# Scheduling of the softmax exponent, reciprocal and normalise steps in the MLA attention block loop on ScalarE and VectorE

A Trainium2 kernel in raw Bass, reviewed for correctness before it was run.

## The reference

~~~python
import jax, jax.numpy as jnp
from jax import lax
import numpy as np
import math
D_MODEL = 1024
BATCH = 1
SEQ = 512
DEPTH = 2
N_A_LAYERS = DEPTH // 2
N_B_LAYERS = DEPTH - N_A_LAYERS
CONV_WIDTH = 3
D_FF = 2816
N_HEADS = 8
QK_NOPE_DIM = 128
QK_ROPE_DIM = 64
V_HEAD_DIM = 128
Q_LORA_RANK = 512
KV_LORA_RANK = 256
ROPE_THETA = 10000.0
RMS_EPS = 1e-6
Q_BLOCK = 128
def rms_norm(x, g):
    xf = x.astype(jnp.float32)
    y = xf * lax.rsqrt(jnp.mean(xf * xf, axis=-1, keepdims=True) + RMS_EPS)
    return (y * g.astype(jnp.float32)).astype(x.dtype)
def causal_dwconv(x, w):
    c = x.shape[-1]
    return lax.conv_general_dilated(
        x, w[:, None, :].astype(x.dtype), window_strides=(1,),
        padding=((CONV_WIDTH - 1, 0),), dimension_numbers=("NWC", "WIO", "NWC"),
        feature_group_count=c)
def rope_tables(seq, dtype):
    inv = 1.0 / (ROPE_THETA ** (jnp.arange(0, QK_ROPE_DIM, 2, dtype=jnp.float32) / QK_ROPE_DIM))
    ang = jnp.arange(seq, dtype=jnp.float32)[:, None] * inv[None, :]
    return jnp.cos(ang).astype(dtype), jnp.sin(ang).astype(dtype)
def apply_rope(x, cos, sin):
    x1, x2 = jnp.split(x, 2, axis=-1)
    return jnp.concatenate([x1 * cos - x2 * sin, x1 * sin + x2 * cos], axis=-1)
def short_conv_mixer(x_n, w_in, conv_w, w_out):
    b, c, h = jnp.split(x_n @ w_in, 3, axis=-1)
    return (b * causal_dwconv(c * h, conv_w)) @ w_out
def conv_ffn(x_n, w_up, conv_w, w_down):
    g, u = jnp.split(causal_dwconv(x_n @ w_up, conv_w), 2, axis=-1)
    return (jax.nn.silu(g) * u) @ w_down
def shared_latent_kv(h, kv_in_norm, w_dkv, kv_norm, w_ukv, cos, sin):
    bsz, seq, _ = h.shape
    ckv = rms_norm(h, kv_in_norm) @ w_dkv
    c_kv, k_rope = ckv[..., :KV_LORA_RANK], ckv[..., KV_LORA_RANK:]
    k_rope = apply_rope(k_rope, cos, sin)
    kv = (rms_norm(c_kv, kv_norm) @ w_ukv).reshape(bsz, seq, N_HEADS, QK_NOPE_DIM + V_HEAD_DIM)
    return kv[..., :QK_NOPE_DIM], kv[..., QK_NOPE_DIM:], k_rope
def mla_attention(x_n, w_dq, q_norm, w_uq, w_o, k_nope, v, k_rope, cos, sin):
    bsz, seq, _ = x_n.shape
    q = (rms_norm(x_n @ w_dq, q_norm) @ w_uq).reshape(bsz, seq, N_HEADS, QK_NOPE_DIM + QK_ROPE_DIM)
    q_nope = q[..., :QK_NOPE_DIM]
    q_rope = apply_rope(q[..., QK_NOPE_DIM:], cos[:, None, :], sin[:, None, :])
    n_blk = seq // Q_BLOCK
    def to_blocks(t):
        return jnp.moveaxis(t.reshape(bsz, n_blk, Q_BLOCK, *t.shape[2:]), 1, 0)
    k_pos = jnp.arange(seq)
    scale = (QK_NOPE_DIM + QK_ROPE_DIM) ** -0.5
    def attend_block(args):
        qn, qr, blk = args
        s = (jnp.einsum('bqhd,bkhd->bhqk', qn, k_nope)
             + jnp.einsum('bqhr,bkr->bhqk', qr, k_rope)).astype(jnp.float32) * scale
        q_pos = blk * Q_BLOCK + jnp.arange(Q_BLOCK)
        s = jnp.where(k_pos[None, :] <= q_pos[:, None], s, -jnp.inf)
        p = jax.nn.softmax(s, axis=-1).astype(v.dtype)
        return jnp.einsum('bhqk,bkhd->bqhd', p, v)
    o = lax.map(attend_block, (to_blocks(q_nope), to_blocks(q_rope), jnp.arange(n_blk)))
    o = jnp.moveaxis(o, 0, 1).reshape(bsz, seq, N_HEADS * V_HEAD_DIM)
    return o @ w_o
def first_inputs(seed: int = 0) -> dict:
    key = jax.random.key(seed)
    ks = jax.random.split(key, 24)
    f32 = jnp.float32
    def w(k, shape, fan_in):
        return jax.random.normal(k, shape, f32) * (fan_in ** -0.5)
    def gain(k, shape):
        return 1.0 + 0.02 * jax.random.normal(k, shape, f32)
    return {
        "x": jax.random.normal(ks[0], (BATCH, SEQ, D_MODEL), f32),
        "a_mix_norm": gain(ks[1], (N_A_LAYERS, D_MODEL)),
        "a_w_in": w(ks[2], (N_A_LAYERS, D_MODEL, 3 * D_MODEL), D_MODEL),
        "a_conv": w(ks[3], (N_A_LAYERS, CONV_WIDTH, D_MODEL), CONV_WIDTH),
        "a_w_out": w(ks[4], (N_A_LAYERS, D_MODEL, D_MODEL), D_MODEL),
        "b_mix_norm": gain(ks[5], (N_B_LAYERS, D_MODEL)),
        "b_w_dq": w(ks[6], (N_B_LAYERS, D_MODEL, Q_LORA_RANK), D_MODEL),
        "b_q_norm": gain(ks[7], (N_B_LAYERS, Q_LORA_RANK)),
        "b_w_uq": w(ks[8], (N_B_LAYERS, Q_LORA_RANK, N_HEADS * (QK_NOPE_DIM + QK_ROPE_DIM)), Q_LORA_RANK),
        "b_w_o": w(ks[9], (N_B_LAYERS, N_HEADS * V_HEAD_DIM, D_MODEL), N_HEADS * V_HEAD_DIM),
        "kv_in_norm": gain(ks[10], (D_MODEL,)),
        "w_dkv": w(ks[11], (D_MODEL, KV_LORA_RANK + QK_ROPE_DIM), D_MODEL),
        "kv_norm": gain(ks[12], (KV_LORA_RANK,)),
        "w_ukv": w(ks[13], (KV_LORA_RANK, N_HEADS * (QK_NOPE_DIM + V_HEAD_DIM)), KV_LORA_RANK),
        "ffn_norm": gain(ks[14], (DEPTH, D_MODEL)),
        "ffn_w_up": w(ks[15], (DEPTH, D_MODEL, 2 * D_FF), D_MODEL),
        "ffn_conv": w(ks[16], (DEPTH, CONV_WIDTH, 2 * D_FF), CONV_WIDTH),
        "ffn_w_down": w(ks[17], (DEPTH, D_FF, D_MODEL), D_FF),
        "final_norm": gain(ks[18], (D_MODEL,)),
    }
def first_block(x, a_mix_norm, a_w_in, a_conv, a_w_out, b_mix_norm, b_w_dq, b_q_norm, b_w_uq, b_w_o,
              kv_in_norm, w_dkv, kv_norm, w_ukv, ffn_norm, ffn_w_up, ffn_conv, ffn_w_down, final_norm):
    cos, sin = rope_tables(x.shape[1], x.dtype)
    h = x
    shared = None
    for layer in range(DEPTH):
        if layer < N_A_LAYERS:
            h = h + short_conv_mixer(rms_norm(h, a_mix_norm[layer]), a_w_in[layer],
                                     a_conv[layer], a_w_out[layer])
        else:
            j = layer - N_A_LAYERS
            k_nope, v, k_rope = shared
            h = h + mla_attention(rms_norm(h, b_mix_norm[j]), b_w_dq[j], b_q_norm[j], b_w_uq[j],
                                  b_w_o[j], k_nope, v, k_rope, cos, sin)
        h = h + conv_ffn(rms_norm(h, ffn_norm[layer]), ffn_w_up[layer], ffn_conv[layer], ffn_w_down[layer])
        if layer == N_A_LAYERS - 1:
            shared = shared_latent_kv(h, kv_in_norm, w_dkv, kv_norm, w_ukv, cos, sin)
    return rms_norm(h, final_norm)
DEPTH_2 = 1
HEAD_DIM = 64
A_GROUPS = 4
A_WIDTH = A_GROUPS * HEAD_DIM
CHUNK = 128
B_HEADS = 6
B_WIDTH = B_HEADS * HEAD_DIM
DIL_PAIRS = ((128, 1), (512, 4), (2048, 16))
C_HEADS_PER_GROUP = 2
C_GROUPS = len(DIL_PAIRS)
C_HEADS = C_GROUPS * C_HEADS_PER_GROUP
C_WIDTH = C_HEADS * HEAD_DIM
C_DILATIONS = tuple(d for (w, d) in DIL_PAIRS for _ in range(C_HEADS_PER_GROUP))
N_OFFSETS = DIL_PAIRS[0][0] // DIL_PAIRS[0][1] + 1
MIX_WIDTH = A_WIDTH + B_WIDTH + C_WIDTH
IN_WIDTH = 2 * A_WIDTH + 3 * B_WIDTH + 3 * C_WIDTH
EPS = 1e-6
N_MOD = 6
def _rmsnorm(x, g):
    x32 = x.astype(jnp.float32)
    y = x32 * lax.rsqrt(jnp.mean(x32 * x32, axis=-1, keepdims=True) + EPS)
    return (y * g.astype(jnp.float32)).astype(x.dtype)
def _rope_tables(positions):
    inv_freq = ROPE_THETA ** (-jnp.arange(0, HEAD_DIM, 2, dtype=jnp.float32) / HEAD_DIM)
    ang = positions.astype(jnp.float32)[..., None] * inv_freq
    return jnp.cos(ang)[:, :, None, :], jnp.sin(ang)[:, :, None, :]
def _rope(x, cos, sin):
    x32 = x.astype(jnp.float32)
    x1, x2 = jnp.split(x32, 2, axis=-1)
    return jnp.concatenate([x1 * cos - x2 * sin, x2 * cos + x1 * sin], axis=-1).astype(x.dtype)
def _spatial_gating(u, v, g_sgu, w_sp, b_sp):
    bsz, seq, _ = u.shape
    n_chunks = seq // CHUNK
    u = jax.nn.gelu(u)
    v = jax.nn.gelu(v).reshape(bsz, n_chunks, CHUNK, A_GROUPS, HEAD_DIM)
    v = _rmsnorm(v, g_sgu.reshape(A_GROUPS, HEAD_DIM))
    causal = jnp.tril(jnp.ones((CHUNK, CHUNK), dtype=bool))
    w_causal = jnp.where(causal[None], w_sp, 0.0).astype(v.dtype)
    mixed = jnp.einsum('gts,bnsgc->bntgc', w_causal, v) + b_sp.T[:, :, None].astype(v.dtype)
    return u * mixed.reshape(bsz, seq, A_WIDTH)
def _stick_breaking(q, k, v):
    bsz, seq, n_heads, dh = q.shape
    n_blocks = seq // Q_BLOCK
    scale = dh ** -0.5
    k_pos = jnp.arange(seq)
    q_blocks = q.reshape(bsz, n_blocks, Q_BLOCK, n_heads, dh).transpose(1, 0, 2, 3, 4)
    def one_block(args):
        q_blk, blk = args
        q_pos = blk * Q_BLOCK + jnp.arange(Q_BLOCK)
        before = (k_pos[None, :] < q_pos[:, None])[None, None]
        z = jnp.einsum('bqhd,bkhd->bhqk', q_blk, k).astype(jnp.float32) * scale
        log_beta = jax.nn.log_sigmoid(z)
        log_stay = jnp.where(before, jax.nn.log_sigmoid(-z), 0.0)
        tail = lax.cumsum(log_stay, axis=3, reverse=True) - log_stay
        weight = jnp.where(before, jnp.exp(log_beta + tail), 0.0)
        return jnp.einsum('bhqk,bkhd->bqhd', weight.astype(v.dtype), v)
    out = lax.map(one_block, (q_blocks, jnp.arange(n_blocks)))
    return out.transpose(1, 0, 2, 3, 4).reshape(bsz, seq, n_heads * dh)
def _dilated_window(q, k, v):
    bsz, seq, n_heads, dh = q.shape
    n_blocks = seq // Q_BLOCK
    scale = dh ** -0.5
    dil = jnp.array(C_DILATIONS, dtype=jnp.int32)
    offsets = jnp.arange(N_OFFSETS, dtype=jnp.int32)
    head_idx = jnp.arange(n_heads)[None, None, :]
    q_blocks = q.reshape(bsz, n_blocks, Q_BLOCK, n_heads, dh).transpose(1, 0, 2, 3, 4)
    def one_block(args):
        q_blk, blk = args
        q_pos = blk * Q_BLOCK + jnp.arange(Q_BLOCK, dtype=jnp.int32)
        idx = q_pos[:, None, None] - offsets[None, :, None] * dil[None, None, :]
        valid = idx >= 0
        idx = jnp.maximum(idx, 0)
        k_g = k[:, idx, head_idx, :]
        v_g = v[:, idx, head_idx, :]
        z = jnp.einsum('bqhd,bqmhd->bqhm', q_blk, k_g).astype(jnp.float32) * scale
        z = jnp.where(valid.transpose(0, 2, 1)[None], z, -jnp.inf)
        z_max = jnp.max(z, axis=-1, keepdims=True)
        p = jnp.exp(z - z_max)
        denom = jnp.sum(p, axis=-1)
        o = jnp.einsum('bqhm,bqmhd->bqhd', p.astype(v.dtype), v_g) / denom[..., None]
        return o.astype(q.dtype), z_max[..., 0] + jnp.log(denom)
    o, lse = lax.map(one_block, (q_blocks, jnp.arange(n_blocks)))
    o = o.transpose(1, 0, 2, 3, 4).reshape(bsz, seq, C_GROUPS, C_HEADS_PER_GROUP, dh)
    lse = lse.transpose(1, 0, 2, 3).reshape(bsz, seq, C_GROUPS, C_HEADS_PER_GROUP)
    alpha = jax.nn.softmax(lse, axis=2)
    return (o * alpha[..., None].astype(o.dtype)).reshape(bsz, seq, n_heads * dh)
def _causal_dwconv(h, w, b):
    seq = h.shape[1]
    hp = jnp.pad(h, ((0, 0), (CONV_WIDTH - 1, 0), (0, 0)))
    out = b.astype(h.dtype)
    for i in range(CONV_WIDTH):
        out = out + w[i].astype(h.dtype) * hp[:, i:i + seq]
    return out
def second_inputs(seed: int = 0) -> dict:
    key = jax.random.key(seed)
    ks = jax.random.split(key, 17)
    f32 = jnp.float32
    def nrm(k, shape, s):
        return jax.random.normal(k, shape, f32) * s
    x = nrm(ks[0], (BATCH, SEQ, D_MODEL), 1.0)
    c = nrm(ks[1], (BATCH, D_MODEL), 1.0)
    offset = jax.random.randint(ks[2], (BATCH, 1), 0, 1024, dtype=jnp.int32)
    positions = jnp.arange(SEQ, dtype=jnp.int32)[None, :] + offset
    w_ada = nrm(ks[3], (DEPTH_2, D_MODEL, N_MOD * D_MODEL), 0.2 * D_MODEL ** -0.5)
    b_ada = nrm(ks[4], (DEPTH_2, N_MOD * D_MODEL), 0.02)
    g_mix = 1.0 + nrm(ks[5], (DEPTH_2, D_MODEL), 0.05)
    w_in = nrm(ks[6], (DEPTH_2, D_MODEL, IN_WIDTH), D_MODEL ** -0.5)
    g_sgu = 1.0 + nrm(ks[7], (DEPTH_2, A_WIDTH), 0.05)
    w_sp = nrm(ks[8], (DEPTH_2, A_GROUPS, CHUNK, CHUNK), CHUNK ** -0.5)
    b_sp = 1.0 + nrm(ks[9], (DEPTH_2, A_GROUPS, CHUNK), 0.1)
    w_out = nrm(ks[10], (DEPTH_2, MIX_WIDTH, D_MODEL), MIX_WIDTH ** -0.5)
    g_ffn = 1.0 + nrm(ks[11], (DEPTH_2, D_MODEL), 0.05)
    w_up = nrm(ks[12], (DEPTH_2, D_MODEL, 2 * D_FF), D_MODEL ** -0.5)
    conv_w = nrm(ks[13], (DEPTH_2, CONV_WIDTH, 2 * D_FF), CONV_WIDTH ** -0.5)
    conv_b = nrm(ks[14], (DEPTH_2, 2 * D_FF), 0.02)
    w_down = nrm(ks[15], (DEPTH_2, D_FF, D_MODEL), D_FF ** -0.5)
    g_final = 1.0 + nrm(ks[16], (D_MODEL,), 0.05)
    return {'x': x, 'c': c, 'positions': positions, 'w_ada': w_ada, 'b_ada': b_ada,
            'g_mix': g_mix, 'w_in': w_in, 'g_sgu': g_sgu, 'w_sp': w_sp, 'b_sp': b_sp,
            'w_out': w_out, 'g_ffn': g_ffn, 'w_up': w_up, 'conv_w': conv_w,
            'conv_b': conv_b, 'w_down': w_down, 'g_final': g_final}
def second_block(x, c, positions, w_ada, b_ada, g_mix, w_in, g_sgu, w_sp, b_sp, w_out,
              g_ffn, w_up, conv_w, conv_b, w_down, g_final):
    bsz, seq, _ = x.shape
    cos, sin = _rope_tables(positions)
    splits = np.cumsum([A_WIDTH, A_WIDTH, B_WIDTH, B_WIDTH, B_WIDTH, C_WIDTH, C_WIDTH]).tolist()
    c_act = jax.nn.silu(c)
    for l in range(DEPTH_2):
        mod = (c_act @ w_ada[l] + b_ada[l])[:, None, :]
        shift1, scale1, gate1, shift2, scale2, gate2 = jnp.split(mod, N_MOD, axis=-1)
        h = _rmsnorm(x, g_mix[l]) * (1.0 + scale1) + shift1
        proj = h @ w_in[l]
        a_u, a_v, b_q, b_k, b_v, c_q, c_k, c_v = jnp.split(proj, splits, axis=-1)
        y_a = _spatial_gating(a_u, a_v, g_sgu[l], w_sp[l], b_sp[l])
        y_b = _stick_breaking(b_q.reshape(bsz, seq, B_HEADS, HEAD_DIM),
                              b_k.reshape(bsz, seq, B_HEADS, HEAD_DIM),
                              b_v.reshape(bsz, seq, B_HEADS, HEAD_DIM))
        y_c = _dilated_window(_rope(c_q.reshape(bsz, seq, C_HEADS, HEAD_DIM), cos, sin),
                              _rope(c_k.reshape(bsz, seq, C_HEADS, HEAD_DIM), cos, sin),
                              c_v.reshape(bsz, seq, C_HEADS, HEAD_DIM))
        y = jnp.concatenate([y_a, y_b, y_c], axis=-1) @ w_out[l]
        x = x + (1.0 + gate1) * y
        h = _rmsnorm(x, g_ffn[l]) * (1.0 + scale2) + shift2
        up = _causal_dwconv(h @ w_up[l], conv_w[l], conv_b[l])
        gate, val = jnp.split(up, 2, axis=-1)
        x = x + (1.0 + gate2) * ((jax.nn.silu(gate) * val) @ w_down[l])
    return _rmsnorm(x, g_final)
def setup_inputs(seed=0):
    out = dict(first_inputs(seed))
    for name, value in second_inputs(seed + 1).items():
        if name != "x":
            out[name + "_2"] = value
    return out
def reference(
    x, a_mix_norm, a_w_in, a_conv, a_w_out, b_mix_norm, b_w_dq, b_q_norm, b_w_uq, b_w_o,
    kv_in_norm, w_dkv, kv_norm, w_ukv, ffn_norm, ffn_w_up, ffn_conv, ffn_w_down, final_norm,
    c_2, positions_2, w_ada_2, b_ada_2, g_mix_2, w_in_2, g_sgu_2, w_sp_2, b_sp_2, w_out_2,
    g_ffn_2, w_up_2, conv_w_2, conv_b_2, w_down_2, g_final_2,
):
    x = first_block(
        x, a_mix_norm, a_w_in, a_conv, a_w_out, b_mix_norm, b_w_dq, b_q_norm, b_w_uq, b_w_o,
        kv_in_norm, w_dkv, kv_norm, w_ukv, ffn_norm, ffn_w_up, ffn_conv, ffn_w_down, final_norm,
    )
    return second_block(
        x, c_2, positions_2, w_ada_2, b_ada_2, g_mix_2, w_in_2, g_sgu_2, w_sp_2, b_sp_2,
        w_out_2, g_ffn_2, w_up_2, conv_w_2, conv_b_2, w_down_2, g_final_2,
    )
_drawn_inputs = setup_inputs
def setup_inputs(seed=0):
    import zlib
    import numpy as np
    out = dict(_drawn_inputs(seed))
    spreads = {}
    factors = {'b_mix_norm': 8.0,
     'b_q_norm': 8.0,
     'kv_in_norm': 8.0,
     'kv_norm': 8.0,
     'ffn_norm': 2.939,
     'g_sgu_2': 5.374,
     'conv_b_2': 4.281,
     'b_sp_2': 2.811}
    for name, (base, spread) in spreads.items():
        noise = np.random.default_rng([zlib.crc32(name.encode()), seed]).standard_normal(out[name].shape)
        drawn = base * np.exp(spread * noise) if base else spread * noise
        out[name] = __import__('jax').numpy.asarray(drawn.astype(out[name].dtype))
    for name, factor in factors.items():
        out[name] = (out[name] * factor).astype(out[name].dtype)
    return out
~~~

## The kernel before

This version passed the check below.

Parts that the change does not touch are left out, as marked.

~~~python
from contextlib import ExitStack
import numpy as np
import concourse.bass as bass
from concourse import mybir
F32 = mybir.dt.float32
F32R = mybir.dt.float32r
I32 = mybir.dt.int32
BF16 = mybir.dt.bfloat16
ACT = mybir.ActivationFunctionType
ALU = mybir.AluOpType
AX_X = mybir.AxisListType.X
P = 128
D = 1024
KD = D // P
S = 512
D_FF = 2816
FF = D_FF // P
HEADS = 8
NOPE, ROPE, VD = 128, 64, 128
Q_LORA, KV_LORA = 512, 256
KQ, KKV = Q_LORA // P, KV_LORA // P
THETA = 10000.0
EPS = 1e-6
MLA_SCALE = float((NOPE + ROPE) ** -0.5)
HD = 64
A_W, B_W, C_W = 256, 384, 384
GROUPS = A_W // HD
B_HEADS = B_W // HD
QK_SCALE = HD ** -0.5
N_OFFSETS = 129
NEG = -1.0e30
BLK = 8
TILE = BLK * P
RAW = 4
SPL = 2
ADA = 6
CONV = 3
# ... lines 38 to 56 left out
PHASES = (
# ... lines 58 to 75 left out
def build(nc, w_tiles, ada_tiles, c_in, x_in, vec_in, const_in, rope_in, mask1_in, mask2_in, gsgu_in, wsp_in, pos_in, out):
    T0, M0, DONE_T, DONE_M = schedule()
    NT = len(DONE_T)
    V = vec_layout()
    C = const_layout()
    ctx = ExitStack()
    with ctx:
        def sb(name, shape, dt=F32, stack=ctx):
            return stack.enter_context(nc.sbuf_tensor(name, shape, dt))
        def sem(name):
            return ctx.enter_context(nc.semaphore(name))
        X = sb("X", [P, KD, S])
        XH = sb("XH", [P, KD, S], F32R)
        XL = sb("XL", [P, KD, S], F32R)
        raw = sb("raw", [P, RAW, TILE])
        WH = [sb(f"WH{i}", [P, TILE], F32R) for i in range(SPL)]
        WL = [sb(f"WL{i}", [P, TILE], F32R) for i in range(SPL)]
# ... lines 93 to 99 left out
        SQ = sb("SQ", [P, 2, S])
        AT = sb("AT", [P, 2, S])
        RA = sb("RA", [P, S])
        RB = sb("RB", [P, S])
# ... lines 104 to 110 left out
        CV = sb("CV", [P, KD, S], F32, st)
        MH = sb("MH", [P, KD, S], F32R, st)
        ML = sb("ML", [P, KD, S], F32R, st)
# ... lines 114 to 117 left out
        HH = sb("HH", [P, FF, S], F32R, st)
        HL = sb("HL", [P, FF, S], F32R, st)
        TG = sb("TG", [P, S + 2], F32, st)
        TU = sb("TU", [P, S + 2], F32, st)
        CG = sb("CG", [P, S], F32, st)
        CU = sb("CU", [P, S], F32, st)
        st.close()
        st = ExitStack()
        QXH = sb("QXH", [P, KD, S], F32R, st)
        QXL = sb("QXL", [P, KD, S], F32R, st)
        st.close()
        st = ExitStack()
        KN = sb("KN", [P, HEADS, S], F32, st)
        VT = sb("VT", [P, HEADS, S], F32, st)
        KR = sb("KR", [P, S], F32, st)
        QN = sb("QN", [P, HEADS, S], F32, st)
        QR = sb("QR", [P, HEADS // 2, S], F32, st)
        stat = sb("stat", [P, 4, 4 * HEADS], F32, st)
        st2 = ExitStack()
        CL = sb("CL", [P, KKV, S], F32, st2)
        CLH = sb("CLH", [P, KKV, S], F32R, st2)
        CLL = sb("CLL", [P, KKV, S], F32R, st2)
        QL = sb("QL", [P, KQ, S], F32, st2)
        st2.close()
        OH = sb("OH", [P, HEADS, S], F32R, st)
        OL = sb("OL", [P, HEADS, S], F32R, st)
        st.close()
        st = ExitStack()
        FT = sb("FT", [P, 12, S], F32, st)
        BV = sb("BV", [P, 4, B_W], F32, st)
        CV0 = sb("CV0", [P, 4, P], F32, st)
        CV12 = sb("CV12", [P, 4, 2 * P], F32, st)
        WS = sb("WS", [P, GROUPS, P], F32, st)
# ... lines 151 to 154 left out
        YA = sb("YA", [P, 4, A_W], F32, st2)
        st2.close()
        ZC = [sb(f"ZC{i}", [P, S + 2 * P], F32, st) for i in range(2)]
        PC = [sb("PC0", [P, S + 2 * P], F32, st)]
        cstat = sb("cstat", [P, 4, 8], F32, st)
        st2 = ExitStack()
        U = sb("U", [P, 4, A_W], F32, st2)
        VV = sb("VV", [P, 4, A_W], F32, st2)
        VN = sb("VN", [P, 4, A_W], F32, st2)
# ... lines 164 to 166 left out
        ZB = [sb(f"ZB{i}", [P, S], F32, st2) for i in range(6)]
        EB = [sb(f"EB{i}", [P, S], F32, st2) for i in range(3)]
        SP = sb("SP", [P, 8, S], F32, st2)
        WT = [sb(f"WT{i}", [P, S], F32, st2) for i in range(3)]
# ... lines 171 to 173 left out
        PCT = [sb(f"PCT{i}", [P, S + 2 * P], F32, st2) for i in range(2)]
        st2.close()
        st.close()
        MB = (AT[:, 0, :], SQ[:, 0, :], AT[:, 1, :], SQ[:, 1, :])
        PB = [SQ[:, 0, :], SQ[:, 1, :], RA[:, :], RB[:, :]]
        SB = (4, 5, 2, 3)
        ps = [ctx.enter_context(nc.psum_tensor(f"ps{i}", [P, S], F32)) for i in range(8)]
        MIXED = (ps[7], ps[4])
# ... lines 182 to 222 left out
        s_s = sem("s_s")
        s_mx = sem("s_mx")
        s_p = sem("s_p")
        s_rs = sem("s_rs")
        s_pn = sem("s_pn")
        s_pt = sem("s_pt")
        s_ptc = sem("s_ptc")
        s_pv = sem("s_pv")
# ... lines 231 to 271 left out
        ADA_AT = ((0, 1), (2,), (3, 4), (5,))
        NORM_CHUNKS = [KD, KD, KD, KKV, KQ, KD, KD, KD, KD]
# ... lines 274 to 277 left out
        RB_AT = {n: i for i, n in enumerate((N_A, N_F0, N_KV, N_LK, N_F1))}
        XLP0 = {E_M2: 0, E_F2: KD // 2}
        NB_KV, NB_Q, NB_M2, NB_F2 = 0, KKV, KKV + KQ, KKV + KQ + KD
        AUX_V, AUX_2 = 0, HEADS
        N_TOK = 2 * (A_W // P) + C_W // P + B_W // P
        AUX_YA = AUX_2 + N_TOK
        BLOCKS_A = 4 * HEADS
        STEPS_B = []
# ... lines 286 to 290 left out
        BLOCKS_B = len(STEPS_B)
        BESIDE = 6
        KEYS_AT = N_TOK + 2 * (B_W // P)
        BANK_R = (5, 6)
        BANK_B = (7, 3, 2)
        def z_bank(b):
            return 4 if b < BESIDE + 2 else (4, 0, 1)[b % 3]
        BANKS_Z, BANKS_T, BANK_C = ((0, 1), (4, 3)), (5, 6), (7, 2)
        def before_b(b):
            return max((c for c in range(b) if (STEPS_B[c][0] - STEPS_B[b][0]) % 2 == 0), default=None)
        PAIR_END = [max(b for b, (h, kb) in enumerate(STEPS_B) if h // 2 == c) for c in range(B_HEADS // 2)]
# ... lines 302 to 397 left out
        def _(act):
# ... lines 399 to 407 left out
            def hi(t, i=0, per=0):
                slot = t % RAW
                act.wait_ge(s_raw[slot], i * (16 * per // RAW) + 16 * (t // RAW + 1))
                nc.scalar.activation(WH[t % SPL][:, :], raw[:, slot, :], ACT.Copy).then_inc(s_hi, 1)
            def ahead(t, i=0, per=0):
                if not isinstance(i, int) or t + i * per + SPL < NT:
# ... lines 414 to 420 left out
            def token_root(n, dim=D):
                act.wait_ge(s_ssum, n + 1 + (n > N_FIN))
                nc.scalar.activation(nt[:, 2, :], ps[4][:, 0:4], ACT.Sqrt, bias=epsc[:, :], scale=1.0 / dim)\
                    .then_inc(s_root, 1)
            def root(n, dim, dst):
                act.wait_ge(s_ssum, n + 1)
                nc.scalar.activation(dst[:, :], ps[4][:, :], ACT.Sqrt, bias=epsc[:, :], scale=1.0 / dim)\
                    .then_inc(s_root, 1)
            def residual(phase, tiles_per_m, gname, n, second=False):
                per = 4 * tiles_per_m
                def body(i):
                    for k in range(4):
# ... lines 433 to 438 left out
                        if gname:
                            nc.scalar.activation(at(XH, m), at(X, m), ACT.Copy, scale=vcol(gname, m))\
                                .then_inc(s_xh, 1)
                        nc.scalar.activation(SQ[:, k % 2, :], at(X, m), ACT.Square).then_inc(s_sq, 1)
                        if second:
                            act.wait_ge(s_acc2, m + 1)
                            apart()
                            nc.scalar.activation(AT[:, k % 2, :], at(X, m), ACT.Square, scale=vcol("final", m))\
                                .then_inc(s_sq2, 1)
                repeat(act, KD // 4, body, peel=KD // 4 if phase == PHASES[-1][0] else 0)
            def up(f, phase, bias):
                def body(i):
                    for j in range(2):
# ... lines 452 to 454 left out
                        apart()
                        nc.scalar.activation(CG[:, :], CG[:, :], ACT.Silu, bias=vcol("conv_b", jj) if bias else 0.0)\
                            .then_inc(s_sg, 1)
                        ahead(t + 1, i, 4)
                        act.wait_ge(s_h, jj + (FF * f + 1))
                        apart()
                        nc.scalar.activation(at(HH, jj), CU[:, :], ACT.Copy).then_inc(s_hh, 1)
                repeat(act, FF // 2, body)
            hi(0)
            act.wait_ge(s_in["vec"], 16)
            for m in range(KD):
                if m % 2 == 0:
                    act.wait_ge(s_in[f"x{m // 2}"], 16)
                nc.scalar.activation(XH[:, m, :], X[:, m, :], ACT.Copy, scale=vcol("a_mix", m)).then_inc(s_xh, 1)
                if m == 3:
                    hi(1)
            for m in range(KD):
                if m >= 2:
                    act.wait_ge(s_acc, m - 1)
                nc.scalar.activation(SQ[:, m % 2, :], X[:, m, :], ACT.Square).then_inc(s_sq, 1)
                if m == 4:
                    ahead(T0["A_CH"])
            act.wait_ge(s_set, 1)
            def a_ch(i):
                for k in range(4):
                    if isinstance(i, int) and k == 2:
                        act.wait_ge(s_in["c"], 16)
                        nc.scalar.activation(crow[:, :], crow[:, :], ACT.Silu).then_inc(s_cact, 1)
                        root(N_A, D, rb)
                    if not isinstance(i, int) or k > 0:
                        ahead(T0["A_CH"] + k, i, 4)
            repeat(act, 4, a_ch, peel=1)
            def a_b(i):
                for k in range(4):
                    ahead(T0["A_B"] + k, i, 4)
                    act.wait_ge(s_y, i * 4 + (k + 1))
                    apart()
                    nc.scalar.activation(at(MH, i * 4 + k), CU[:, :], ACT.Copy).then_inc(s_yh, 1)
            repeat(act, 2, a_b)
            residual("A_OUT", 1, "ffn_norm0", N_F0)
            root(N_F0, D, rb)
            up(0, "UP0", False)
            residual("DN0", 3, "kv_in", N_KV)
            ahead(T0["DKV"])
            root(N_KV, D, rb)
            for m in range(KD):
                nc.scalar.activation(QXH[:, m, :], X[:, m, :], ACT.Copy, scale=vcol("b_mix", m)).then_inc(s_xh, 1)
                if m % 4 == 3:
                    ahead(T0["DKV"] + 1 + m // 4)
            for k in range(KKV):
                act.wait_ge(s_ev, M0["DKV"] + k + 1)
                square(N_LK, k, k, CL[:, k, :])
            ahead(T0["DQ"])
            root(N_LK, KV_LORA, rbl)
            ahead(T0["DQ"] + 1)
            for m in range(KKV):
                act.wait_ge(s_nb, NB_KV + m + 1)
                nc.scalar.activation(CLH[:, m, :], CL[:, m, :], ACT.Copy, scale=vcol("kv_norm", m)).then_inc(s_lh, 1)
            for k in range(KQ):
                if k > 1:
                    ahead(T0["DQ"] + k)
                act.wait_ge(s_ev, M0["DQ"] + k + 1)
                square(N_LQ, k, k, QL[:, k, :])
            ahead(T0["UKV"])
            token_root(N_LQ, Q_LORA)
            def take_v(h):
                act.wait_ge(s_aux, AUX_V + h + 1)
                nc.scalar.activation(VT[:, h, :], ps[5 + (AUX_V + h) % 2][:, :], ACT.Copy).then_inc(s_auxev, 1)
            take_v(0)
            take_v(1)
            ahead(T0["UKV"] + 1)
            for k in range(2, 4):
                take_v(2 * k - 2)
                take_v(2 * k - 1)
                if k == 2:
                    for m in range(KQ):
                        act.wait_ge(s_nb, NB_Q + m + 1)
                        nc.scalar.activation(XH[:, m, :], QL[:, m, :], ACT.Copy, scale=vcol("q_norm", m))\
                            .then_inc(s_lh, 1)
                ahead(T0["UKV"] + k)
            take_v(6)
            take_v(7)
            for k in range(6):
                ahead(T0["UQ"] + k)
            def head_hi(h):
                act.wait_ge(s_pv, 4 * h + 4)
                nc.scalar.activation(OH[:, h, :], ps[h % 2][:, :], ACT.Copy).then_inc(s_oh, 1)
            for a in range(BLOCKS_A + 1):
                if a < BLOCKS_A:
                    L = (a % 4 + 1) * P
                    if a >= 4:
                        act.wait_ge(s_pt, a - 3)
                    act.wait_ge(s_mx, a + 1)
                    nc.scalar.activation(PB[a % 4][:, 0:L], ps[SB[a % 4]][:, 0:L], ACT.Exp,
                                         bias=stat[:, 1, a:a + 1], scale=MLA_SCALE,
                                         accum_out=stat[:, 2, a:a + 1]).then_inc(s_p, 1)
                b = a - 1
                if b >= 0:
                    L = (b % 4 + 1) * P
                    act.wait_ge(s_rs, b + 1)
                    nc.scalar.activation(PB[b % 4][:, 0:L], PB[b % 4][:, 0:L], ACT.Copy,
                                         scale=stat[:, 3, b:b + 1]).then_inc(s_pn, 1)
                if a % 4 == 0 and a >= 8:
                    head_hi(a // 4 - 2)
            head_hi(HEADS - 1)
            residual("WO", 1, "ffn_norm1", N_F1)
            root(N_F1, D, rb)
            up(1, "UP1", False)
            residual("DN1", 3, None, N_FIN, second=True)
            act.dma_start(MK1[:, :, :], mask1_in).then_inc(s_in["mask"], 16)
            act.dma_start(MK2[:, :], mask2_in).then_inc(s_in["mask"], 16)
            act.dma_start(WS[:, :, :], wsp_in).then_inc(s_in["wsp"], 16)
            act.dma_start(posi[:, :], pos_in).then_inc(s_in["pos"], 16)
            act.wait_ge(s_ms, 1)
            nc.scalar.activation(nt[:, 2:4, :], nt[:, 0:2, :], ACT.Sqrt).then_inc(s_root, 1)
            def modulated(nb0, shift):
                for m in range(KD):
                    act.wait_ge(s_nb, nb0 + m + 1)
                    b = mod[:, shift * KD + m:shift * KD + m + 1]
                    if m % 2 == 0:
                        nc.scalar.activation(XH[:, m, :], MB[m % 4], ACT.Identity, bias=b).then_inc(s_xh, 1)
                    else:
                        ch.link(nc.scalar.activation(MB[m % 4], MB[m % 4], ACT.Identity, bias=b))
                        nc.scalar.activation(XH[:, m, :], MB[m % 4], ACT.Copy).then_inc(s_xh, 1)
            modulated(NB_M2, 0)
            def weight(b):
                N = S - STEPS_B[b][1] * P
                if b >= 3:
                    act.wait_ge(s_bo, b - 2)
                act.wait_ge(s_wa, b + 1)
                nc.scalar.activation(WT[b % 3][:, 0:N], ZB[b % 6][:, 0:N], ACT.Exp).then_inc(s_w, 1)
            def pair_hi(c):
                act.wait_ge(s_bo, PAIR_END[c] + 1)
                nc.scalar.activation(XH[:, 2 + c, :], ps[BANK_B[c]][:, :], ACT.Copy).then_inc(s_y2h, 1)
            def stick(b):
                if b < BLOCKS_B:
                    N = S - STEPS_B[b][1] * P
                    if b >= 3:
                        act.wait_ge(s_sp, b - 2)
                    act.wait_ge(s_zb, b + 1)
                    E = EB[b % 3][:, 0:N]
                    ch.link(nc.scalar.activation(E, ZB[b % 6][:, 0:N], ACT.Abs))
                    ch.link(nc.scalar.activation(E, E, ACT.Exp, scale=-1.0))
                    nc.scalar.activation(E, E, ACT.Ln, bias=1.0).then_inc(s_ln, 1)
                if b >= 4:
                    weight(b - 4)
                if b - 6 in PAIR_END[:-1]:
                    pair_hi(PAIR_END.index(b - 6))
            for k in range(22):
                ahead(T0["IN2"] + k)
                if k == 6:
                    act.wait_ge(s_arg, 1)
                    nc.scalar.activation(sin_t[:, :], RA[:, :], ACT.Sin, scale=vcol("sin_sign", 0)).then_inc(s_trig, 1)
                    act.wait_ge(s_arg, 2)
                    nc.scalar.activation(cos_t[:, :], RB[:, :], ACT.Sin).then_inc(s_trig, 1)
                if k == 7:
                    act.wait_ge(s_auxev, AUX_2 + 4)
                    nc.scalar.activation(VV[:, :, :], VV[:, :, :], ACT.Gelu_apprx_tanh).then_inc(s_gelu, 1)
                    nc.scalar.activation(U[:, :, :], U[:, :, :], ACT.Gelu_apprx_tanh).then_inc(s_gelu, 1)
                if k == 9:
                    act.wait_ge(s_vs, 1)
                    nc.scalar.activation(vst[:, 1, :], vst[:, 0, :], ACT.Sqrt, bias=epsc[:, :], scale=1.0 / HD)\
                        .then_inc(s_vr, 1)
                if k == KEYS_AT:
                    nc.scalar.preload_act_table_set("natural_log_exp_and_others")
                if k >= KEYS_AT:
                    stick(k - KEYS_AT)
            def class_hi(r):
                act.wait_ge(s_co, 2 * r + 2)
                nc.scalar.activation(XH[:, 5:8, r::4],
                                     ps[BANK_C[r % 2]][:, 0:3 * P].rearrange("p (c q) -> p c q", c=3),
                                     ACT.Copy).then_inc(s_y2h, 1)
            def window_exp(u):
                if u >= 3:
                    act.wait_ge(s_ct, u - 2)
                act.wait_ge(s_cm, u + 1)
                nc.scalar.activation(PC[u % 3][:, :], ZC[u % 2][:, :], ACT.Exp, bias=cstat[:, 1, u:u + 1],
                                     accum_out=cstat[:, 2, u:u + 1]).then_inc(s_cp, 1)
            def window_norm(u):
                act.wait_ge(s_crs, u + 1)
                nc.scalar.activation(PC[u % 3][:, :], PC[u % 3][:, :], ACT.Copy, scale=cstat[:, 3, u:u + 1])\
                    .then_inc(s_cn, 1)
            for b in range(BESIDE, BLOCKS_B + 4):
                stick(b)
                if b == BESIDE + 1:
                    for c in range(A_W // P):
                        act.wait_ge(s_aux, AUX_YA + c + 1)
                        nc.scalar.activation(XH[:, c, :], ps[2 + c][:, :], ACT.Copy).then_inc(s_y2h, 1)
                if b == BLOCKS_B + 1:
                    window_exp(0)
# ... lines 645 to 661 left out
        def _(dve):
# ... lines 663 to 673 left out
            def inverse(n, dst):
                dve.wait_ge(s_root, n + 1)
                v.reciprocal(dst[:, :], dst[:, :]).then_inc(s_rb, 1)
                dve.wait_ge(s_rb, RB_AT[n] + 1)
                ch.link(v.memset(acc[:, :], 0.0))
# ... lines 679 to 711 left out
            def up(f, phase, deferred):
                w = f"ffn_conv{f}"
                zero_pads()
                def body(i):
                    for j in range(2):
                        jj = i * 2 + j
                        for half, (pad, dst) in enumerate(((TG, CG), (TU, CU))):
                            M = M0[phase] + 2 * j + half
# ... lines 720 to 747 left out
            def adaln(i, q):
# ... lines 749 to 751 left out
                w = ada[:, q, :]
                v.scalar_tensor_tensor(w, w, 1.0, crow[:, :], ALU.mult, ALU.mult, accum_out=dst).then_inc(s_ada, 1)
            dve.wait_ge(s_cact, 1)
            def a_ch(i):
                for k in range(2):
                    for half, dst in enumerate((CG, CU)):
                        M = M0["A_CH"] + 2 * k + half
# ... lines 759 to 799 left out
            def token_inverse(n):
                dve.wait_ge(s_root, n + 1)
                ch.link(v.reciprocal(nt[:, 4, :], nt[:, 2, :]))
                spread(RA, nt[:, 4, :])
            def to_aux(aux, M):
# ... lines 805 to 808 left out
            ropes = [0]
            def rope(M, dst, scale=1.0, by=None):
                if ropes[0]:
                    dve.wait_ge(s_qk, ropes[0])
# ... lines 813 to 819 left out
                for row in range(0, P, 32):
                    other = row ^ 32
                    ch.step(v.scalar_tensor_tensor(RB[row:row + 32, :], x[other:other + 32, :], scale,
                                                   sin_t[other:other + 32, :], ALU.mult, ALU.mult))
                if by is not None:
                    ch.wait()
                ins = v.scalar_tensor_tensor(RA[:, :], x[:, :], scale, cos_t[:, :], ALU.mult, ALU.mult)
                if by is None:
                    ins.then_inc(s_ev, 1)
                    dve.wait_ge(s_ev, M + 1)
                    ch.wait()
                else:
                    ch.link(ins)
                v.tensor_tensor(dst, RA[:, :], RB[:, :], ALU.add).then_inc(s_qk, 1)
            def take(aux, dst, src=None):
                dve.wait_ge(s_aux, aux + 1)
                v.tensor_copy(dst, ps[5 + aux % 2][:, :] if src is None else src(ps[5 + aux % 2]))\
                    .then_inc(s_auxev, 1)
            for m in range(KD):
                lo_half(QXH[:, m, :], QXL[:, m, :], X[:, m, :], vcol("b_mix", m), (s_xh, KD * E_Q + m + 1), s_xl)
            for k in range(KKV):
                product(M0["DKV"] + k)
                v.tensor_tensor(CL[:, k, :], ps[(M0["DKV"] + k) % 4][:, :], rb[:, :], ALU.mult).then_inc(s_ev, 1)
                add_square(N_LK, k, k)
            dve.wait_ge(s_in["rope"], 32)
            rope(M0["DKV"] + KKV, KR[:, :], by=rb)
            inverse(N_LK, rbl)
            for m in range(KKV):
                v.tensor_tensor(CL[:, m, :], CL[:, m, :], rbl[:, :], ALU.mult).then_inc(s_nb, 1)
            for m in range(KKV):
                lo_half(CLH[:, m, :], CLL[:, m, :], CL[:, m, :], vcol("kv_norm", m), (s_lh, m + 1), s_ll)
            for k in range(KQ):
                product(M0["DQ"] + k)
                v.tensor_tensor(QL[:, k, :], ps[(M0["DQ"] + k) % 4][:, :], rb[:, :], ALU.mult).then_inc(s_ev, 1)
                add_square(N_LQ, k, k)
            for t in range(HEADS // 2):
                for g in range(2):
                    h, M = 2 * t + g, M0["UKV"] + 4 * t + 2 * g
                    product(M)
                    v.tensor_copy(KN[:, h, :], ps[M % 4][:, :]).then_inc(s_ev, 1)
                    to_aux(AUX_V + h, M + 1)
                if t == 0:
                    dve.wait_ge(s_qk, 1)
                    token_inverse(N_LQ)
                    ch.link(v.memset(acc[:, :], 0.0))
                if t == 1:
                    dve.wait_ge(s_bc, 1)
                    for m in range(KQ):
                        v.tensor_tensor(QL[:, m, :], QL[:, m, :], ps[4][:, :], ALU.mult).then_inc(s_nb, 1)
                if t == 2:
                    for m in range(KQ):
                        lo_half(XH[:, m, :], XL[:, m, :], QL[:, m, :], vcol("q_norm", m), (s_lh, KKV + m + 1), s_ll)
            for p in range(HEADS // 2):
                rope(M0["UQ"] + p, QR[:, p, :])
            for h in range(HEADS):
                M = M0["UQ"] + HEADS // 2 + h
                product(M)
                v.tensor_copy(QN[:, h, :], ps[M % 4][:, :]).then_inc(s_ev, 1)
            dve.wait_ge(s_in["const"], 16)
            v.tensor_copy(mask16[:, 0, :], cc("ident")).then_inc(s_m16, 1)
            v.tensor_copy(mask16[:, 1, :], cc("causal_neg")).then_inc(s_m16, 1)
            v.tensor_copy(mask16[:, 2, :], cc("strict_neg")).then_inc(s_m16, 1)
            def head_lo(h):
                dve.wait_ge(s_oh, h + 1)
                v.tensor_tensor(OL[:, h, :], ps[h % 2][:, :], f32(OH[:, h, :]), ALU.subtract).then_inc(s_ol, 1)
            for a in range(BLOCKS_A + 3):
                if a < BLOCKS_A:
                    L = (a % 4 + 1) * P
                    dve.wait_ge(s_s, a + 1)
                    ch.link(v.reduce_max(stat[:, 0, a:a + 1], ps[SB[a % 4]][:, 0:L], AX_X))
                    v.tensor_scalar(stat[:, 1, a:a + 1], stat[:, 0, a:a + 1], -MLA_SCALE, None, ALU.mult)\
                        .then_inc(s_mx, 1)
                b = a - 3
                if 0 <= b:
                    L = (b % 4 + 1) * P
                    dve.wait_ge(s_pt, b + 1)
                    if b >= 2:
                        dve.wait_ge(s_pv, b - 1)
                    v.tensor_copy(AT[:, b % 2, 0:L], ps[6 + b % 2][:, 0:L]).then_inc(s_ptc, 1)
                b = a - 1
                if 0 <= b < BLOCKS_A:
                    dve.wait_ge(s_p, b + 1)
                    v.reciprocal(stat[:, 3, b:b + 1], stat[:, 2, b:b + 1]).then_inc(s_rs, 1)
                if a % 4 == 1 and a >= 9:
                    head_lo(a // 4 - 2)
            head_lo(HEADS - 1)
            residual("WO", 1, E_F1, "ffn_norm1", N_F1)
            inverse(N_F1, rb)
            up(1, "UP1", True)
            for half in range(2):
                v.memset(rbl[:, half * (S // 2):(half + 1) * (S // 2)], 0.0).then_inc(s_acc2, 1)
            residual("DN1", 3, None, None, N_FIN, second=True)
            dve.wait_ge(s_ssum, N_FIN + 2)
            ch.link(v.tensor_scalar(nt[:, 0, :], ps[4][:, 0:4], 1.0 / D, EPS, ALU.mult, ALU.add))
            ch.link(v.reciprocal(nt[:, 0, :], nt[:, 0, :]))
            ch.link(v.tensor_tensor(nt[:, 1, :], ps[4][:, 4:8], nt[:, 0, :], ALU.mult))
            v.tensor_scalar(nt[:, 1, :], nt[:, 1, :], 1.0 / D, EPS, ALU.mult, ALU.add).then_inc(s_ms, 1)
            dve.wait_ge(s_root, N_FIN + 1)
            ch.link(v.reciprocal(nt[:, 4, :], nt[:, 3, :]))
            ch.link(v.tensor_tensor(nt[:, 4, :], nt[:, 4, :], nt[:, 2, :], ALU.mult))
            spread(RA, nt[:, 4, :])
            spread(RB, nt[:, 2, :])
            dve.wait_ge(s_bc, 2)
            def modulated(e, nb0, row, shift, r):
                for m in range(KD + 1):
                    if m < KD:
                        if m >= 4 and m % 2 == 0:
                            dve.wait_ge(s_xl, XL0[e] + m // 2 - 1)
                        elif m >= 4:
                            dve.wait_ge(s_xlp, XLP0[e] + m // 2 - 1)
                        v.scalar_tensor_tensor(MB[m % 4], X[:, m, :], gm[:, row, m:m + 1], r[:, :],
                                               ALU.mult, ALU.mult).then_inc(s_nb, 1)
                    k = m - 1
                    if k >= 0 and k % 2 == 0:
                        dve.wait_ge(s_xh, KD * e + k + 1)
                        v.scalar_tensor_tensor(XL[:, k, :], MB[k % 4],
                                               mod[:, shift * KD + k:shift * KD + k + 1], f32(XH[:, k, :]),
                                               ALU.add, ALU.subtract).then_inc(s_xl, 1)
            modulated(E_M2, NB_M2, 0, 0, ps[4])
            dve.wait_ge(s_bc, 3)
            def first_result(m):
                v.scalar_tensor_tensor(X[:, m, :], X[:, m, :], vcol("final", m), ps[7][:, :], ALU.mult, ALU.mult)\
                    .then_inc(s_x, 1)
            two_pi = 2.0 * np.pi
            part1 = 6.28125
            part2 = 507.0 / 2 ** 18
            part3 = two_pi - part1 - part2
            magic = 1.5 * 2 ** 23
            limit = 3.1415925
            def positions():
                dve.wait_ge(s_in["pos"], 16)
                ch.link(v.tensor_copy(rbl[:, :], posi[:, :]))
                ch.link(v.tensor_scalar(rbl[:, :], rbl[:, :], vcol("inv_freq", 0), None, ALU.mult))
            def angle(dst, quarter):
                ch.link(v.tensor_scalar(acc[:, :], rbl[:, :], 1.0 / two_pi, quarter, ALU.mult, ALU.add))
                ch.link(v.tensor_scalar(acc[:, :], acc[:, :], magic, None, ALU.add))
                ch.link(v.tensor_scalar(acc[:, :], acc[:, :], -magic, None, ALU.add))
                ch.link(v.scalar_tensor_tensor(dst[:, :], acc[:, :], -part1, rbl[:, :], ALU.mult, ALU.add))
                ch.link(v.scalar_tensor_tensor(dst[:, :], acc[:, :], -part2, dst[:, :], ALU.mult, ALU.add))
                ch.link(v.scalar_tensor_tensor(dst[:, :], acc[:, :], -part3, dst[:, :], ALU.mult, ALU.add))
                ch.link(v.tensor_scalar(dst[:, :], dst[:, :], quarter * two_pi, limit, ALU.add, ALU.min))
                v.tensor_scalar(dst[:, :], dst[:, :], -limit, None, ALU.max).then_inc(s_arg, 1)
            def in_tile(k):
                M, aux = M0["IN2"] + k, AUX_2 + k
                if k < N_TOK:
                    to_aux(aux, M)
                elif k < KEYS_AT:
                    product(M)
                    v.tensor_scalar(FT[:, k - N_TOK + 6, :], ps[M % 4][:, :], QK_SCALE if k < N_TOK + 3 else 1.0, None,
                                    ALU.mult).then_inc(s_ev, 1)
                else:
                    if k == KEYS_AT:
                        dve.wait_ge(s_trig, 2)
                    rope(M, FT[:, k - KEYS_AT, :], scale=QK_SCALE if k < KEYS_AT + 3 else 1.0)
            def blocks(bank):
                return bank[:, :].rearrange("p (n f) -> p n f", n=4)
# ... lines 976 to 993 left out
            def v_norm():
                dve.wait_ge(s_vr, 1)
                ch.link(v.reciprocal(vst[:, 2, :], vst[:, 1, :]))
                ch.link(v.tensor_tensor(by_group(VN[:, :, :]), by_group(VV[:, :, :]),
                                        vst[:, 2, :].unsqueeze(2).to_broadcast([P, 4 * GROUPS, HD]), ALU.mult))
# ... lines 999 to 1010 left out
            def logits(b):
                N = S - STEPS_B[b][1] * P
# ... lines 1013 to 1016 left out
            def softplus(b):
                kb = STEPS_B[b][1]
                N = S - kb * P
# ... lines 1020 to 1025 left out
            def exponent(b):
                h, kb = STEPS_B[b]
                N = S - kb * P
                Z = ZB[b % 6]
# ... lines 1030 to 1081 left out
            def window_sum(u):
                dve.wait_ge(s_cp, u + 1)
                v.reciprocal(cstat[:, 3, u:u + 1], cstat[:, 2, u:u + 1]).then_inc(s_crs, 1)
            def window_copy(u):
                dve.wait_ge(s_ct, u + 1)
# ... lines 1087 to 1129 left out
        def _(pe):
# ... lines 1131 to 1194 left out
            def down(f, phase):
                def body(i):
                    for k in range(4):
                        M = M0[phase] + k
# ... lines 1199 to 1227 left out
            for t in range(HEADS // 2):
                tile_ready(T0["UKV"] + t)
                for j in range(4):
                    M = M0["UKV"] + 4 * t + j
# ... lines 1232 to 1246 left out
            for t in range(6):
                tile_ready(T0["UQ"] + t)
                for j in range(2):
                    M = M0["UQ"] + 2 * t + j
# ... lines 1251 to 1257 left out
                    if t == 0:
                        h = HEADS - 2 + j
                        turn(AUX_V + h, M0["UKV"] + 2 * h + 1)
            pe.wait_ge(s_qk, 1 + HEADS // 2)
            pe.wait_ge(s_ev, M0["WO"])
            pe.wait_ge(s_auxev, AUX_V + HEADS)
            pe.wait_ge(s_m16, 3)
            for a in range(BLOCKS_A + 4):
                if a < BLOCKS_A:
                    h, qb = a // 4, a % 4
                    L, half = (qb + 1) * P, h % 2 * HD
                    bank = ps[SB[a % 4]]
                    if a >= 4:
                        pe.wait_ge(s_p, a - 3)
                    mm(bank[:, 0:L], QN[:, h, qb * P:L], KN[:, h, 0:L], start=True, stop=False)
                    mm(bank[:, L - P:L], mask16[:, 0, :], mask16[:, 1, :], start=False, stop=False,
# ... lines 1274 to 1276 left out
                b = a - 2
                if 0 <= b < BLOCKS_A:
                    pe.wait_ge(s_pn, b + 1)
                    if b >= 2:
                        pe.wait_ge(s_ptc, b - 1)
                    for kb in range(b % 4 + 1):
                        last = nc.tensor.transpose(ps[6 + b % 2][:, kb * P:(kb + 1) * P],
                                                   PB[b % 4][:, kb * P:(kb + 1) * P], cc("ident"))
                    last.then_inc(s_pt, 1)
                b = a - 4
                if 0 <= b:
# ... lines 1288 to 1294 left out
                    last.then_inc(s_pv, 1)
            pe.wait_ge(s_ol, HEADS)
            out_product("WO", (OH, OL), lambda k: None)
            up(1, "UP1", E_F1, N_F1)
# ... lines 1299 to 1385 left out
            for b in range(BESIDE + 2, BLOCKS_B + 5):
                if b == BLOCKS_B:
                    pe.wait_ge(s_qk, 1 + HEADS // 2 + 2 * (C_W // P))
                    pe.wait_ge(s_zb, BLOCKS_B)
                    window_logits(0)
# ... lines 1391 to 1435 left out
def constants():
    C = const_layout()
# ... lines 1438 to 1462 left out
def kernel(**inputs):
# ... lines 1464 to 1470 left out
    V = vec_layout()
# ... lines 1472 to 1495 left out
    hw = np.arange(NOPE + ROPE)
    uq_cols = np.concatenate([h * (NOPE + ROPE) + hw[NOPE:] for h in range(HEADS)]
                             + [h * (NOPE + ROPE) + hw[:NOPE] for h in range(HEADS)])
    dkv_cols = np.concatenate([np.arange(KV_LORA + ROPE), KV_LORA + np.arange(ROPE)])
    offs = np.cumsum([0, A_W, A_W, B_W, B_W, B_W, C_W, C_W, C_W])
# ... lines 1501 to 1522 left out
    aps = {n: nc.dram_tensor(n, v.shape, mybir.dt.from_np(v.dtype), kind="ExternalInput").ap()
           for n, v in arrays.items()}
    out = nc.dram_tensor("out_x", (P, KD, S), F32, kind="ExternalOutput").ap()
# ... lines 1526 to 1530 left out
~~~

## The change

The MLA attention loop runs 32 query blocks (8 heads of 4) through scores, row maximum, exponent, reciprocal of the row sum, normalisation, transpose and the product with V. The change removes the one-block lag between the exponent and its normalisation. VectorE now takes the reciprocal of block `a` in trip `a`, and ScalarE scales the block immediately after its exponent, so the probabilities reach TensorE's transpose sooner. ScalarE's loop shrinks to `BLOCKS_A` trips, and the evacuation of head 6 that used to fall in trip 32 moves behind the loop.

~~~diff
--- before.py
+++ after.py
@@ -538,25 +538,22 @@
                 ahead(T0["UQ"] + k)
             def head_hi(h):
                 act.wait_ge(s_pv, 4 * h + 4)
                 nc.scalar.activation(OH[:, h, :], ps[h % 2][:, :], ACT.Copy).then_inc(s_oh, 1)
-            for a in range(BLOCKS_A + 1):
-                if a < BLOCKS_A:
-                    L = (a % 4 + 1) * P
-                    if a >= 4:
-                        act.wait_ge(s_pt, a - 3)
-                    act.wait_ge(s_mx, a + 1)
-                    nc.scalar.activation(PB[a % 4][:, 0:L], ps[SB[a % 4]][:, 0:L], ACT.Exp,
-                                         bias=stat[:, 1, a:a + 1], scale=MLA_SCALE,
-                                         accum_out=stat[:, 2, a:a + 1]).then_inc(s_p, 1)
-                b = a - 1
-                if b >= 0:
-                    L = (b % 4 + 1) * P
-                    act.wait_ge(s_rs, b + 1)
-                    nc.scalar.activation(PB[b % 4][:, 0:L], PB[b % 4][:, 0:L], ACT.Copy,
-                                         scale=stat[:, 3, b:b + 1]).then_inc(s_pn, 1)
+            for a in range(BLOCKS_A):
+                L = (a % 4 + 1) * P
+                if a >= 4:
+                    act.wait_ge(s_pt, a - 3)
+                act.wait_ge(s_mx, a + 1)
+                nc.scalar.activation(PB[a % 4][:, 0:L], ps[SB[a % 4]][:, 0:L], ACT.Exp,
+                                     bias=stat[:, 1, a:a + 1], scale=MLA_SCALE,
+                                     accum_out=stat[:, 2, a:a + 1]).then_inc(s_p, 1)
+                act.wait_ge(s_rs, a + 1)
+                nc.scalar.activation(PB[a % 4][:, 0:L], PB[a % 4][:, 0:L], ACT.Copy,
+                                     scale=stat[:, 3, a:a + 1]).then_inc(s_pn, 1)
                 if a % 4 == 0 and a >= 8:
                     head_hi(a // 4 - 2)
+            head_hi(HEADS - 2)
             head_hi(HEADS - 1)
             residual("WO", 1, "ffn_norm1", N_F1)
             root(N_F1, D, rb)
             up(1, "UP1", False)
@@ -895,12 +892,11 @@
                     dve.wait_ge(s_pt, b + 1)
                     if b >= 2:
                         dve.wait_ge(s_pv, b - 1)
                     v.tensor_copy(AT[:, b % 2, 0:L], ps[6 + b % 2][:, 0:L]).then_inc(s_ptc, 1)
-                b = a - 1
-                if 0 <= b < BLOCKS_A:
-                    dve.wait_ge(s_p, b + 1)
-                    v.reciprocal(stat[:, 3, b:b + 1], stat[:, 2, b:b + 1]).then_inc(s_rs, 1)
+                if a < BLOCKS_A:
+                    dve.wait_ge(s_p, a + 1)
+                    v.reciprocal(stat[:, 3, a:a + 1], stat[:, 2, a:a + 1]).then_inc(s_rs, 1)
                 if a % 4 == 1 and a >= 9:
                     head_lo(a // 4 - 2)
             head_lo(HEADS - 1)
             residual("WO", 1, E_F1, "ffn_norm1", N_F1)
~~~

## The check

The check is the build for the chip, then a run in the instruction-level simulator with its race detector on. The run must end, and the outputs must be finite and agree with the reference within bounds. The ways it can end:

A. it passes
B. a data race: two accesses to the same memory (SBUF, PSUM or DRAM) that nothing orders, a PSUM bank conflict among them
C. a semaphore race: a wait that different increments can meet, or an increment or clear that is not ordered with a wait and can change what the wait sees
D. deadlock or hang: instructions wait on each other for ever, whether the build finds the cycle, the simulator stops, or the run times out
E. NaN or inf turns up in an output or on the way
F. wrong values: finite, but they differ from the reference by more than the check allows
G. a read of memory that was never written or still holds another tile's data, or an access out of bounds
H. the build refuses the kernel: no space, an operand or instruction that the hardware rules do not allow, or a check of the builder such as low-precision accumulation
I. the chip stops the program with an error

## The review, before the run

The main risk is a deadlock. ScalarE now stops inside trip a for VectorE (`act.wait_ge(s_rs, a + 1)`), and VectorE stops inside trip a for ScalarE (`dve.wait_ge(s_p, a + 1)`).

**Waits per trip**
- VectorE trip a, in order: `s_s >= a+1`, increments s_mx; `s_pt >= a-2` and `s_pv >= a-4`, increments s_ptc for block a-3; `s_p >= a+1`, increments s_rs.
- ScalarE trip a: `s_pt >= a-3`, `s_mx >= a+1`, exponent, `s_rs >= a+1`, normalise.
- TensorE trip a: `s_p >= a-3` for scores; `s_pn >= a-1` and `s_ptc >= a-3` to transpose block a-2; then the V product of block a-4.

**Cycle search**
- s_mx(a) comes before the s_p wait in the same VectorE trip, so exp(a) can start. It then feeds the reciprocal, which feeds the normalise.
- VectorE trip a needs the transpose of a-3 and V product a-5, both from TensorE trip a-1. That trip needs s_pn = a-2 (ScalarE trip a-3) and s_ptc = a-4 (VectorE trip a-2).
- Scores of block a need exp(a-4).
- ScalarE trip a needs the transpose of a-4, from TensorE trip a-2. That needs norm(a-4) and the copy of a-6.
- Every dependency points to an earlier trip or an earlier place in the same trip, so there is no cycle.

**Head evacuation**
- `head_hi(a // 4 - 2)` now fires at a = 8, 12, …, 28, which is heads 0 to 5. The explicit calls add 6 and 7, so s_oh reaches 8 in head order.
- head_hi(h) sits in ScalarE trip 4h+8 and needs s_pv = 4h+4, from TensorE trip 4h+7. That trip needs only norm(4h+5) and VectorE trip 4h+6.
- head_lo(h) sits in VectorE trip 4h+9, after rs(4h+8), so it does not hold up the normalise ahead of head_hi(h).
- For the tail, head_lo(6) at a = 33 waits for s_oh = 7, and head_hi(6) needs s_pv = 28 from TensorE trip 31. head_hi(7) needs s_pv = 32 from TensorE trip 35, which needs the copy of block 31 in VectorE trip 34. Neither head_hi(6) nor head_lo(6) waits on head_hi(7).

**Counts:** s_p, s_rs and s_pn still rise by 32, each from one engine in block order. The VectorE loop still has 35 trips, and `if a < BLOCKS_A` limits reciprocals to 32. No wait can be met by a different engine's increment.

**Data ordering**
- PB: the normalise works in place directly behind the exponent on the same engine. The Trainium skill's VectorE page warns that program order alone does not make a same-engine read-after-write safe, and names a ScalarE accumulator output among the stale cases. Here the order runs exp → s_p → reciprocal → s_rs → normalise, so a semaphore path covers both PB and stat.
- PB reuse: exp(a) overwrites PB[a%4] only after `act.wait_ge(s_pt, a - 3)`, meaning block a-4 is transposed. Transposes wait for s_pn.
- stat: each block has its own column. Row 2 is read after s_p and row 3 after s_rs.
- Score banks (4, 5, 2, 3): VectorE's maximum finishes before s_mx, ScalarE reads next, and TensorE rewrites after `pe.wait_ge(s_p, a - 3)`.
- Transpose banks 6/7 and AT: their waits are unchanged.
- Output banks 0/1: head_lo follows head_hi through s_oh. The first V product of head h+2 needs the copy of block 4h+8, made in VectorE trip 4h+11, after head_lo(h) in trip 4h+9. That placement is unchanged.
- After the loop, head_hi(7) at s_pv = 32 implies all PB reads are done before `residual` writes SQ.

**Numerics and build:** instructions, operands, shapes and dtypes are the same, and no allocation changes. The cost is less overlap between ScalarE and VectorE, which is a matter of time only.

The place that deserves the least trust is the mutual wait within one trip, together with the hidden waits of the V product. The count above closes the first, and the change does not touch the second.

Chances: A 94%, B 2%, C 1%, D 2%, E 0.2%, F 0.4%, G 0.2%, H 0.1%, I 0.1%.

Forecast: A.

## The result

The version passed the check.

## Which parts matter

Each of these was run through the same check:

- the change without its part at lines 542 to 559 (from `for a in range(BLOCKS_A + 1):`) of the kernel before: passed the check
- the change without its part at lines 899 to 902 (from `b = a - 1`) of the kernel before: passed the check

## Why

The change moves two instructions within a web of semaphore waits. It holds because each wait still names the right block and is met by work that precedes the point where its owner stops.

**Mutual wait in one trip.**
- VectorE trip a first waits `dve.wait_ge(s_s, a + 1)` and raises `s_mx`. It then copies transposed block a-3, and only after that waits `dve.wait_ge(s_p, a + 1)`.
- ScalarE trip a waits `act.wait_ge(s_mx, a + 1)`, runs the exponent, which raises `s_p`, and then waits `act.wait_ge(s_rs, a + 1)`.
- The maximum comes before VectorE's stop and the exponent before ScalarE's stop, so each engine has already issued what the other needs.
- Moving the reciprocal's wait above the `reduce_max` would break this. VectorE would hold `s_mx(a)` behind `s_p(a)`, while ScalarE held `s_p(a)` behind `s_mx(a)`.

**Copy between maximum and reciprocal.** In VectorE trip a the copy needs `s_pt` at a-2 and `s_pv` at a-4. TensorE's transpose of block a-3 and V product of block a-5 both stand in its trip a-1. That transpose waits for the normalise of block a-3, which ScalarE issues in its trip a-3, and for the copy of block a-5 from VectorE trip a-2. All of this lies in earlier trips.

**Head evacuation.**
- For heads 0 to 5 the new ScalarE order puts `head_hi(h)` in trip 4h+8, after the normalise of block 4h+8. It used to follow the exponent of block 4h+8 and the normalise of block 4h+7.
- `head_lo(h)`, in VectorE trip 4h+9, therefore now also depends on the reciprocal of block 4h+8. That reciprocal stands in VectorE trip 4h+8, ahead of `head_lo(h)`.
- The tail keeps its order. Old trip 32 issued the normalise of block 31 and then `head_hi(6)`; the new code issues the same two, with `head_hi(HEADS - 2)` after the loop.
- Without that line `s_oh` would stop at 6. `head_lo(6)`, in VectorE trip 33, would wait for 7, and the next increment would have to come from `head_hi(7)`, which waits for `s_pv` at 32. The V product of block 31, whose lines are left out, must follow the copy that VectorE makes in trip 34, behind `head_lo(6)`, so the waits would close into a deadlock. Not run.

**Data.** The in-place normalise reads `PB[a % 4]` and `stat[:, 3, a:a + 1]`. The chain exponent, `s_p`, reciprocal, `s_rs`, normalise orders both. A slot is overwritten only after `act.wait_ge(s_pt, a - 3)`, when block a-4 has been transposed. Dropping the `s_rs` wait would leave row 3 of `stat` unordered with its reader.

**The two part runs.**
- With the old ScalarE loop and the new VectorE code, the reciprocal is early and the normalise comes one trip later. This passed.
- With the new ScalarE loop and the old VectorE code, the reciprocal of block a sits in VectorE trip a+1. It stands behind the scores of block a+1, the transpose of block a-2 and the V product of block a-4.
- Those need the exponent of a-3, the normalise of a-2 and still older work, all ahead of ScalarE's stop in trip a. In trip 4h+9 the old code also has the reciprocal above `head_lo`. This passed too.
- So neither half depends on the other; the two placements of the reciprocal both pass the check with both ScalarE orders.

**Not settled.** The waits inside the V product and part of the score block are left out of the listing, so the reuse of banks 0 and 1 rests on the runs rather than on shown lines. No timing is shown, so whether the shorter lag gains or loses time is open.

## On a chip

The pass shows ordering and values in the simulator; how the tighter exchange between ScalarE and VectorE affects time on a chip rests on nothing shown. The Trainium skill's VectorE page reports that on trn2 a ScalarE accumulator output is read stale when it is the `scale` operand of the next instruction on the same engine with no semaphore between them; here the code passes the sum through `s_p` and `s_rs`, so that hazard is covered.

## The review in hindsight

The forecast was right. The deciding step was the cycle search: the review listed each engine's waits in order within a trip and noted that "s_mx(a) comes before the s_p wait in the same VectorE trip, so exp(a) can start". It also checked the new dependency of the head evacuation, that `head_lo(h)` in trip 4h+9 stands "after rs(4h+8)", and counted `s_oh` to 8.

One weakness is that two statements were firmer than the listing allows: that TensorE trip 4h+7 "needs only" the named work, and that the first V product of a later head needs a particular copy. Both run through lines left out. The review did name the hidden waits of the V product as a place of least trust, and the change left them alone.

It also did not compare the old and new ScalarE order directly. That comparison shows that the tail is the same sequence and that `head_hi` moved only past one normalise.

## What to carry to other kernels

When a pipelined loop loses a stage of lag, write out each engine's instruction order before and after, and trace first the pairs that changed places, together with the waits that lead into them. Where two engines now wait for each other in one trip, check that each issues what the other needs before it stops. When a loop loses its last trip, list every conditional that fired there and confirm that it still runs once, with the same final semaphore count. A passing run of each half alone shows that, under that check, the halves do not rely on each other.
